# A change to a kernel

A Trainium2 kernel in Tile. Each change is traced through the code before it is run; then its result is given, and at the end why.

## The inputs

From the reference program:

~~~python
D_MODEL = 1024
BATCH = 1
SEQ = 256
DEPTH = 2
DEC_BATCH = 1
DEC_SEQ = 512
PAST_LEN = 128
A_HEADS = 4
A_HEAD_DIM = 128
A_WIDTH = A_HEADS * A_HEAD_DIM
A_CHUNK = 64
B_GROUPS = ((128, 1), (512, 4), (2048, 16))
B_HEADS_PER_GROUP = 4
B_HEADS = B_HEADS_PER_GROUP * len(B_GROUPS)
B_HEAD_DIM = 64
B_WIDTH = B_HEADS * B_HEAD_DIM
B_QBLOCK = 64
C_WIDTH = D_MODEL
CONV_WIDTH = 31
D_FF = 4 * D_MODEL
REL_BUCKETS = 32
REL_MAX_DIST = 1024
AB_IN = 5 * A_WIDTH + 3 * B_WIDTH
AB_OUT = A_WIDTH + B_WIDTH
N_AB = (DEPTH + 1) // 2
N_C = DEPTH // 2
ALPHA = (2 * DEPTH) ** 0.25
BETA = (8 * DEPTH) ** -0.25
LN_EPS = 1e-5
RMS_EPS = 1e-6
NEG_INF = -1e30
kernel_name = 'hybrid_hgrn2_dilated_conformer_encoder'
_drawn_inputs = setup_inputs
def setup_inputs(seed: int = 0) -> dict:
    key = jax.random.key(seed)
    ks = jax.random.split(key, 21)
    def nrm(k, shape, scale):
        return jax.random.normal(k, shape, jnp.float32) * scale
    return {
        'x_prompt': nrm(ks[0], (BATCH, SEQ, D_MODEL), 1.0),
        'x_sample': nrm(ks[1], (DEC_BATCH, DEC_SEQ, D_MODEL), 1.0),
        'rel_bias': nrm(ks[2], (REL_BUCKETS, B_HEADS), 0.5),
        'hgrn_lb': nrm(ks[3], (2, DEPTH + 1, A_WIDTH), 0.5),
        'w_in_ab': nrm(ks[4], (N_AB, D_MODEL, AB_IN), D_MODEL ** -0.5),
        'hgrn_norm': 1.0 + nrm(ks[5], (N_AB, A_WIDTH), 0.05),
        'w_out_ab': nrm(ks[6], (N_AB, AB_OUT, D_MODEL), BETA * AB_OUT ** -0.5),
        'w_in_c': nrm(ks[7], (N_C, D_MODEL, 2 * C_WIDTH), D_MODEL ** -0.5),
        'b_in_c': nrm(ks[8], (N_C, 2 * C_WIDTH), 0.02),
        'dw_c': nrm(ks[9], (N_C, CONV_WIDTH, C_WIDTH), CONV_WIDTH ** -0.5),
        'dw_b_c': nrm(ks[10], (N_C, C_WIDTH), 0.02),
        'cnorm_g': 1.0 + nrm(ks[11], (N_C, C_WIDTH), 0.05),
        'cnorm_b': nrm(ks[12], (N_C, C_WIDTH), 0.02),
        'w_out_c': nrm(ks[13], (N_C, C_WIDTH, D_MODEL), BETA * C_WIDTH ** -0.5),
        'b_out_c': nrm(ks[14], (N_C, D_MODEL), 0.02),
        'ln_mix_g': 1.0 + nrm(ks[15], (DEPTH, D_MODEL), 0.05),
        'ln_mix_b': nrm(ks[16], (DEPTH, D_MODEL), 0.02),
        'mlp_w1': nrm(ks[17], (DEPTH, D_MODEL, D_FF), D_MODEL ** -0.5),
        'mlp_w2': nrm(ks[18], (DEPTH, D_FF, D_MODEL), BETA * D_FF ** -0.5),
        'ln_ffn_g': 1.0 + nrm(ks[19], (DEPTH, D_MODEL), 0.05),
        'ln_ffn_b': nrm(ks[20], (DEPTH, D_MODEL), 0.02),
    }
def setup_inputs(seed=0):
    import zlib
    import numpy as np
    out = dict(_drawn_inputs(seed))
    spreads = {}
    factors = {'rel_bias': 5.792,
     'hgrn_lb': 8.0,
     'hgrn_norm': 7.854,
     'b_in_c': 8.0,
     'dw_b_c': 7.115,
     'cnorm_g': 4.397,
     'cnorm_b': 8.0,
     'b_out_c': 4.076}
    for name, (base, spread) in spreads.items():
        noise = np.random.default_rng([zlib.crc32(name.encode()), seed]).standard_normal(out[name].shape)
        drawn = base * np.exp(spread * noise) if base else spread * noise
        out[name] = __import__('jax').numpy.asarray(drawn.astype(out[name].dtype))
    for name, factor in factors.items():
        out[name] = (out[name] * factor).astype(out[name].dtype)
    return out
~~~

## The kernel

This version passes the check below. Parts that the changes do not touch are left out, as marked.

~~~python
import math
from contextlib import ExitStack
import numpy as np
import concourse.bass as bass
import concourse.tile as tile
from concourse import bacc as _bacc
from concourse import mybir
from concourse.bass_utils import run_bass_kernel_spmd
F32 = mybir.dt.float32
F32R = mybir.dt.float32r
U8 = mybir.dt.uint8
AF = mybir.ActivationFunctionType
ALU = mybir.AluOpType
AX = mybir.AxisListType
PSUM = bass.MemoryType.PSUM
DRAM = bass.MemoryType.DRAM
P = 128
D = 1024
KD = D // P
TS = 512
TP = 256
T = TS + TP
NT = T // P
DFF = 4096
DEPTH = 2
NC = 8
DEFER = 8
EARLY = 4
RAW = 3
WL = 5
WH = 5
BUFS = {"t": 13, "w": 8, "y": 1}
LOW = (500, 500)
HIGH = 3000
# ... lines 35 to 39 left out
FAST = (FAST0, FAST1, FAST2, FAST3)
SLOW = (3, 3, 3, SLOW3)
MIX = (1, 2, 2, 1, 4)
CMIX = (5,)
PT = "s"
NPOS = (0, 1)
FLIP = -1
MARK = 5
WAIT = 7
SYNC = mybir.DependencyInfo(mybir.DependencyClass.Sync, mybir.DependencyReason.DATA)
ORDER = mybir.DependencyInfo(mybir.DependencyClass.NoSync, mybir.DependencyReason.DATA)
CUT = (2, 2)
ELV = 2
LATE = (-5, -2, -1)
NORM = (60, 60)
PSB = {"g": 3, "s": 3, "c": 2}
ALPHA = (2 * DEPTH) ** 0.25
LN_EPS = 1e-5
RMS_EPS = 1e-6
NEG = -1e30
AW = 512
BW = 768
GROUPS = ((128, 1), (512, 4), (2048, 16))
BUCKETS = 32
MAXDIST = 1024
TAPS = 31
HALO = TAPS // 2
RELW = 383
UPAD = TS + TP + 3 * HALO
UOUT = TS + TP + HALO
SEG = ((0, TS), (TS, TP))
AB = {"g": 8, "e": 1, "at": 1, "qq": 1, "mv": 2, "oa": 4, "ob": 6}
LEVELS = (1, 2, 4, 8, 16, 32, 64)
def _buckets(rel):
    half = BUCKETS // 2
    exact = half // 2
    n = np.abs(rel)
    large = exact + (np.log(np.maximum(n, 1) / exact) / np.log(MAXDIST / exact) * (half - exact)).astype(np.int32)
    large = np.minimum(large, half - 1)
    return np.where(rel > 0, half, 0) + np.where(n < exact, n, large)
def _fm(w):
    n = w.shape[1] // P
    return w.reshape(KD, P, n, P).transpose(2, 1, 0, 3).reshape(n, P, D)
def _bm(w, nf):
    k = w.shape[0] // P
    q = D // nf
    n = w.shape[1] // nf
    return w.reshape(k // q, q, P, n, nf).transpose(0, 3, 2, 1, 4).reshape(k // q, n, P, D)
class Kernel:
    def __init__(self, tc, ins, outs, ctx):
        self.tc, self.nc, self.i, self.o, self.ctx = tc, tc.nc, ins, outs, ctx
        self.n = 0
        self.post = False
        self.turn = 0
        self.mark = None
        self.flight = []
        self.x = [None, None]
        self.plan = []
        self.ready = {}
        self.issued = 0
        self.taken = 0
    def name(self, s):
        self.n += 1
        return f"{s}_{self.n}"
    def pool(self, ctx, name, bufs, **kw):
        kw.setdefault("reuse_waits", "tile")
        return ctx.enter_context(self.tc.tile_pool(name=name, bufs=bufs, **kw))
    def sb(self, pool, shape, tag, dt=F32, bufs=None):
        kw = {} if bufs is None else {"bufs": bufs}
        return pool.tile(shape, dt, tag=tag, name=self.name(tag), **kw)
    def ps(self, tag):
        if tag == "s" and not self.post:
            self.turn ^= 1
            tag = "sc"[self.turn]
        return self.psum.tile([P, 512], F32, tag=tag, name=self.name(tag), bufs=PSB[tag])
    def split(self, src, hi, lo, eng=None):
        nc = self.nc
        nc.scalar.activation(hi, src, AF.Copy)
        return (eng or nc.vector).tensor_tensor(lo, src, hi.bitcast(F32), ALU.subtract)
    def advance(self, upto):
        nc = self.nc
        while self.issued < min(upto, len(self.plan)):
            key, src = self.plan[self.issued]
            raw = self.sb(self.wp, [P, D], "raw", F32, RAW)
            nc.sync.dma_start(raw, src)
            hi = self.sb(self.wp, [P, D], "wh", F32R, WH)
            lo = self.sb(self.wp, [P, D], "wl", F32R, WL)
            self.split(raw, hi, lo, nc.gpsimd if self.issued in self.onpool else None)
            self.ready[self.issued] = (key, hi, lo)
            self.issued += 1
    def unit(self, key, ahead=3):
        self.advance(self.taken + 1 + ahead)
        k, hi, lo = self.ready.pop(self.taken)
        assert k == key, (k, key)
        self.taken += 1
        return hi, lo
    def gemm_fm(self, key, ahead=3, segs=(0, 1)):
# ... lines 137 to 139 left out
        for s in segs:
            p = self.ps("g")
            (xh, xl), n = self.x[s], SEG[s][1]
            for k in range(KD):
                h = wh[:, k * P : (k + 1) * P]
                l = wl[:, k * P : (k + 1) * P]
                for j, (w, x) in enumerate(((h, xh), (h, xl), (l, xh))):
                    mm = nc.tensor.matmul(p[:, 0:n], w, x[:, k, :], start=k == 0 and j == 0,
                                          stop=k == KD - 1 and j == 2)
            out[s] = p
        return out
    def after(self, ins, mark, how=ORDER):
        self.tc.add_manual_dep(ins.ins, mark.ins.name, how, reason="the first products go first")
    def gemm_tm(self, out, lhs, rhs):
        nc = self.nc
        n = len(lhs)
        for k in range(n):
            (ah, al), (wh, wl) = lhs[k], rhs[k]
            for j, (a, w) in enumerate(((ah, wh), (ah, wl), (al, wh))):
                nc.tensor.matmul(out, a, w, start=k == 0 and j == 0, stop=k == n - 1 and j == 2)
    def bcast_load(self, pool, tag, src):
        t = self.sb(pool, [P, D], tag)
        self.nc.gpsimd.dma_start(t, src.partition_broadcast(P))
        return [t[:, 0:512], t[:, 512:D]]
    def new_x(self, segs=(0, 1)):
        for s in segs:
            self.x[s] = [self.sb(self.xp, [P, KD, SEG[s][1]], f"x{s}{n}", F32R) for n in "hl"]
    def xt(self, k, t):
        s, c = (0, t) if t < 4 else (1, t - 4)
        return tuple(a[:, k, c * P : (c + 1) * P] for a in self.x[s])
    def normalize(self, r, g, b, fast, eng, out):
# ... lines 171 to 186 left out
        else:
# ... lines 188 to 191 left out
            for q in range(2):
                nc.vector.tensor_tensor(half[q], half[q], g[q], ALU.mult)
                eng.tensor_tensor(half[q], half[q], b[q], ALU.add)
        if out is not None:
            for q in range(2):
                nc.sync.dma_start(out[:, q * 512 : (q + 1) * 512], half[q])
    def transpose_split(self, i, r):
        nc = self.nc
        for q in range(2):
            pt = self.ps(PT)
            for c in range(4):
                k = 4 * q + c
                nc.tensor.transpose(pt[:, c * P : (c + 1) * P], r[:, k * P : (k + 1) * P], self.ident)
            v = pt.rearrange("p (c t) -> p c t", c=4)
            s, c = (0, i) if i < 4 else (1, i - 4)
            self.split(v, *(a[:, 4 * q : 4 * q + 4, c * P : (c + 1) * P] for a in self.x[s]))
    def accumulate(self, rt, half, p, first):
        dst = rt[:, half * 512 : (half + 1) * 512]
        if first:
            self.nc.vector.scalar_tensor_tensor(dst, dst, ALPHA, p, ALU.mult, ALU.add)
        else:
            self.nc.vector.tensor_tensor(dst, dst, p, ALU.add)
# ... lines 214 to 230 left out
    def plan_units(self):
        i, pl = self.i, self.plan
        for g in range(3):
            for j in range(4):
                pl.append((("b", g, j), i["w_b"][4 * g + j]))
            for u in range(2):
                pl.append((("vb", g, u), i["w_vb"][u, g]))
        for u in range(4):
            pl.append((("va", u), i["w_va"][u, 0]))
        for h in range(4):
            for j in range(4):
                pl.append((("a", h, j), i["w_a"][4 * h + j]))
        for lo, hi in ((0, 3), (3, 5)):
            for half in range(2):
                for u in range(lo, hi):
                    pl.append((("oab", half, u), i["w_oab"][u, half]))
        def up(l, c, js):
            pl.extend((("w1", l, 4 * c + j), i["w1"][l, 4 * c + j]) for j in js)
        def down(l, c):
            pl.extend((("w2", l, c, half, u), i["w2"][l, 2 * c + u, half]) for half in range(2) for u in range(2))
        def pair(l, c):
            pl.extend((("w2", l, c + u // 2, half, u % 2), i["w2"][l, 2 * c + u, half]) for half in range(2)
                      for u in range(4))
        def conv_in(j):
            pl.extend((("c", j, n), i["w_c"][n * KD + j]) for n in range(2))
        def conv_out(half):
            pl.extend((("oc", half, u), i["w_oc"][u, half]) for u in range(4))
        self.onpool = set()
        win = False
        for step in self.steps():
            n0 = len(pl)
            if step[0] == "cin":
                win = True
            if step[2] == (0, 1):
                win = False
            {"up": up, "down": down, "pair": pair, "cin": conv_in, "cout": conv_out}.get(step[0], lambda *_: None)(*step[1])
            if win:
                self.onpool.update(n0 + q for q in range(len(pl) - n0))
    def steps(self):
        both, sm, pr = (0, 1), (0,), (1,)
        first = NC - DEFER
        def chain(l, chunks):
            c0, s0 = chunks[0]
            seq = [("up", (l, c0, range(4)), s0)]
            for (c, s), nxt in zip(chunks, chunks[1:] + [None]):
                if nxt:
                    seq.append(("up", (l, nxt[0], range(1)), nxt[1]))
                seq.append(("down", (l, c), s))
                if nxt:
                    seq.append(("up", (l, nxt[0], range(1, 4)), nxt[1]))
            return seq
# ... lines 282 to 285 left out
        def take(n):
            out = pieces[:n]
            del pieces[:n]
            return out
        def ln(n, s, mid):
            tiles = range(4) if s == sm else range(4, NT)
            k = CUT[n - 1] if s == sm else 0
            return [("ln", (n,), s), ("lt", (n, tiles[:k]), s)] + mid + [("lt", (n, tiles[k:]), s)]
# ... lines 294 to 322 left out
    def t(self, tag, dt=F32):
        return self.sb(self.ap, [P, T], tag, dt, AB[tag])
    def ab_consts(self):
        nc, i = self.nc, self.i
# ... lines 327 to 337 left out
        nc.vector.tensor_tensor(mx, mx, lbr[:, :, 2, :], ALU.max)
        nc.vector.tensor_tensor(lbr, lbr, mx[:, :, None, :].to_broadcast([P, 2, 3, 4]), ALU.subtract)
        nc.scalar.activation(lbr, lbr, AF.Exp)
        nc.vector.tensor_tensor(mx, lbr[:, :, 0, :], lbr[:, :, 1, :], ALU.add)
# ... lines 342 to 347 left out
    def bias_tables(self):
# ... lines 349 to 358 left out
        for g in range(3):
            p = self.ps("s")
            src = oh[:, g, 0:RELW] if g < 2 else oh2[:, 0:RELW]
            mm = nc.tensor.matmul(p[0:4, 0:RELW], rb[:, 4 * g : 4 * g + 4], src, start=True, stop=True)
            self.after(mm, self.mark, SYNC)
            row = self.sb(self.ap, [P, 2, T], "qq", bufs=AB["qq"])[0:4, 0, 0:384]
            if g < 2:
                nc.vector.tensor_tensor(row[:, 0:RELW], p[0:4, 0:RELW], bm[:, g, 0:RELW], ALU.add)
            else:
                nc.vector.tensor_copy(row[:, 0:RELW], p[0:4, 0:RELW])
            dt = self.dram.tile([4, P, RELW], F32, tag=f"bt{g}", name=f"bt{g}")
            nc.gpsimd.dma_start(dt, row[:, None, 0:RELW].to_broadcast([4, P, RELW]))
            t = self.sb(self.rp, [P, D], "r")
            w = 256 if g == 0 else 128
            shift = RELW // 2 - (64 if g == 0 else 0)
            src = bass.AP(tensor=dt.tensor, offset=dt.offset + shift, ap=[[RELW - 1, P], [P * RELW, 4], [1, w]])
            nc.gpsimd.dma_start(t[:, 0 : 4 * w].rearrange("p (h c) -> p h c", h=4), src)
            if g:
                bk = self.t("mv")[:, 0 : 2 * P].rearrange("p (a b) -> p a b", a=2)
                nc.gpsimd.dma_start(bk, i["block"][:, 2 * (g - 1) : 2 * g, :])
                v = t.rearrange("p (s h c) -> p s h c", s=2, h=4)
                nc.vector.tensor_tensor(v[:, 1], v[:, 0], bk[:, 1][:, None, :].to_broadcast([P, 4, P]), ALU.add)
                if g == 2:
                    nc.vector.tensor_tensor(v[:, 0], v[:, 0], bk[:, 0][:, None, :].to_broadcast([P, 4, P]), ALU.add)
            self.bt.append(t)
        sel = self.t("e")[0:12]
        nc.gpsimd.dma_start(sel, i["sel"].rearrange("r j p -> r (j p)"))
        self.selr = self.sb(self.ap, [P, 2, T], "qq", F32R, AB["qq"])[0:12, 0, :].rearrange("r (j p) -> r j p", j=6)
        nc.gpsimd.tensor_copy(self.selr.rearrange("r j p -> r (j p)"), sel)
    def perm(self, ap2, g, sample):
        r = GROUPS[g][1]
        return ap2.rearrange("p (r i) -> p i r", r=r)
    def nat(self, ap2, g, sample):
        r = GROUPS[g][1]
        return ap2.rearrange("p (i r) -> p i r", r=r)
    def attn_gemm(self, g):
# ... lines 395 to 410 left out
        for k in range(KD):
            h, l = us[k // 4]
            c = slice((k % 4) * 256, (k % 4 + 1) * 256)
            rhs.append((h[:, c], l[:, c]))
        v = [self.t("mv" if g else "oa") for _ in range(2)]
        for t in range(NT):
            p = self.ps("g")
            ts = slice(t * P, (t + 1) * P)
            self.gemm_tm(p[:, 0:256], [self.xt(k, t) for k in range(KD)], rhs)
            dst = v[t // 3][:, (t % 3) * 256 : (t % 3 + 1) * 256]
# ... lines 421 to 424 left out
        if g:
            r = GROUPS[g][1]
            dv = self.dram.tile([T, 256], F32, tag=f"dv{g}", name=f"dv{g}")
# ... lines 428 to 437 left out
    def attn_jobs(self, g):
        if g == 0:
            jobs = []
            for base, n in ((0, TS), (TS, TP)):
                for q in range(64, n - 64, P):
                    jobs.append(("mid", [(base + q, P, [(base + q - 64) // P, (base + q + 64) // P])]))
                jobs.append(("edge", [(base, 64, [base // P]), (base + n - 64, 64, [(base + n) // P - 1])]))
            return jobs
        return [("s" if t < 4 else "p", [(t * P, P, [t]), ((t + 1) * P, P, [t + 1])]) for t in (0, 2, 4)]
    def attention(self, g, qk, v):
        nc = self.nc
        ob = [self.t("ob"), self.t("ob")]
        for n, (kind, tiles) in enumerate(self.attn_jobs(g)):
            self.flight.append(self.attn_job(g, kind, tiles, qk, v, ob, n % 2))
            self.flight = [job for job in self.flight[::FLIP] if next(job, 0)][::FLIP]
        return ob
    def drain(self):
        while self.flight:
            self.flight = [job for job in self.flight[::FLIP] if next(job, 0)][::FLIP]
    def attn_job(self, g, kind, tiles, qk, v, ob, odd):
        nc = self.nc
        bt, scr = self.bt[g], self.scr
        rows = tiles[0][1]
        nk = len(tiles[0][2])
        nb = 2 * len(tiles)
        w = nk * P
        sbs, pts = [], []
        mx = self.sb(self.small, [P, 2, 2, 4], "mx")
        for e in range(2):
            ps = self.ps("s")
            hp = slice(64 * e, 64 * e + 64)
            sb = self.t(("e", "at")[e])[:, 0:512] if odd else self.sb(self.at, [P, 512], "sb")
            sbs.append(sb)
            for ti, (q0, _, kts) in enumerate(tiles):
                for hh in range(2):
                    c0 = (2 * ti + hh) * w
                    nc.tensor.matmul(ps[0:rows, c0 : c0 + w], qk[hh][hp, q0 : q0 + rows],
                                     qk[2 + hh][hp, kts[0] * P : kts[0] * P + w], start=True, stop=True)
            if kind == "mid":
                bias = bt.rearrange("p (h c) -> p h c", h=4)[:, e::2, :]
                ov = sb.rearrange("p (h c) -> p h c", h=2)
                nc.vector.tensor_tensor(ov, ps.rearrange("p (h c) -> p h c", h=2), bias, ALU.add)
            elif kind == "edge":
                for ti, b0 in ((0, 64), (1, 0)):
                    bias = bt.rearrange("p (h c) -> p h c", h=4)[0:64, e::2, b0 : b0 + P]
                    cs = slice(ti * 256, ti * 256 + 256)
                    nc.vector.tensor_tensor(sb[0:64, cs].rearrange("p (h c) -> p h c", h=2),
                                            ps[0:64, cs].rearrange("p (h c) -> p h c", h=2), bias, ALU.add)
            else:
                sp = 0 if kind == "s" else 1
                bias = bt.rearrange("p (s h c) -> p s h c", s=2, h=4)[:, sp, e::2, :]
                for ti in range(2):
                    cs = slice(ti * 256, ti * 256 + 256)
                    nc.vector.tensor_tensor(sb[:, cs].rearrange("p (h c) -> p h c", h=2),
                                            ps[:, cs].rearrange("p (h c) -> p h c", h=2), bias, ALU.add)
            nt = len(tiles)
            mv = mx[0:rows, 0:nt, 0, e::2]
            nc.vector.tensor_reduce(mv, sb[0:rows, 0 : nb * w].rearrange("p (t b c) -> p t b c", t=nt, b=2),
# ... lines 496 to 498 left out
            for b in range(nb):
                cs = slice(b * w, (b + 1) * w)
                nc.scalar.activation(sb[0:rows, cs], sb[0:rows, cs], AF.Exp, bias=nm[0:rows, b : b + 1],
                                     accum_out=mx[0:rows, b // 2, 1, 2 * (b % 2) + e : 2 * (b % 2) + e + 1])
        yield 1
        for e in range(2):
            sb = sbs[e]
            pt = self.ps("s")
            for b in range(4):
                nc.tensor.transpose(pt[:, b * P : b * P + rows], sb[0:rows, b * P : (b + 1) * P],
                                    self.ident[0:rows, 0:rows])
            ptsb = self.sb(self.at, [P, 512], "pt")
            src = pt.rearrange("p (b c) -> p b c", b=4)[:, :, 0:rows]
            dst = ptsb.rearrange("p (b c) -> p b c", b=4)[:, :, 0:rows]
            if e:
                nc.vector.tensor_copy(dst, src)
            else:
                nc.scalar.activation(dst, src, AF.Copy)
            pts.append(ptsb)
        yield 1
        po = self.ps("s")
        for ti, (q0, _, kts) in enumerate(tiles):
            for hh in range(2):
                for e in range(2):
                    c0 = (2 * ti + hh) * P
                    for n, kt in enumerate(kts):
                        vv = v[kt // 3][:, (kt % 3) * 256 + (2 * hh + e) * 64 :][:, 0:64]
                        b = (2 * ti + hh) * nk + n
                        nc.tensor.matmul(po[64 * e : 64 * e + 64, c0 : c0 + rows], vv,
                                         pts[e][:, b * P : b * P + rows], start=n == 0, stop=n == len(kts) - 1)
        for hh in range(2):
            if g == 0:
                for ti, (q0, _, kts) in enumerate(tiles):
                    c0 = (2 * ti + hh) * P
                    nc.vector.tensor_copy(ob[hh][:, q0 : q0 + rows], po[:, c0 : c0 + rows])
            else:
                q0 = tiles[0][0]
                r = GROUPS[g][1]
                s0, sl = (0, TS) if kind == "s" else (TS, TP)
                ln = sl // r
                r0 = (q0 - s0) // ln
                nr = 256 // ln
                dst = ob[hh][:, s0 : s0 + sl].rearrange("p (i r) -> p r i", r=r)[:, r0 : r0 + nr, :]
                src = po.rearrange("p (t h c) -> p t h c", t=2, h=2)[:, :, hh, :]
                if ln <= P:
                    per = P // ln
                    dst = dst.rearrange("p (t r) i -> p t r i", t=2)
                    src = src.rearrange("p t (r i) -> p t r i", r=per)
                    for t in range(2):
                        nc.vector.tensor_copy(dst[:, t], src[:, t])
        for ti, (q0, _, kts) in enumerate(tiles):
            src = mx[0:rows, ti].rearrange("p k h -> p (k h)")
            if g == 0:
                nc.gpsimd.dma_start(scr[q0 : q0 + rows, g], src)
            else:
                s0, sl = (0, TS) if q0 < TS else (TS, TP)
                r = GROUPS[g][1]
                ln = sl // r
                r0 = (q0 - s0) // ln
                nr = P // ln
                dst = scr[s0 : s0 + sl, g].rearrange("(i r) k -> r i k", r=r)
                nc.gpsimd.dma_start(dst[r0 : r0 + nr], src)
    def cross_group(self, obs):
        nc = self.nc
        scratch = self.t("e")
        stt = scratch[:, 0:144].rearrange("p (t g k h) -> p t g k h", t=NT, g=3, k=2)
        nc.gpsimd.dma_start(stt.rearrange("p t g k h -> p t (g k h)"),
                            self.scr.rearrange("(t p) g k -> p t (g k)", p=P))
        m = lambda g: stt[:, :, g, 0, :]
        d = lambda g: stt[:, :, g, 1, :]
        mx = scratch[:, 144:168].rearrange("p (t h) -> p t h", t=NT)
        z = scratch[:, 168:192].rearrange("p (t h) -> p t h", t=NT)
        c = scratch[:, 192:264].rearrange("p (t g h) -> p t g h", t=NT, g=3)
        nc.vector.tensor_tensor(mx, m(0), m(1), ALU.max)
        nc.vector.tensor_tensor(mx, mx, m(2), ALU.max)
        for g in range(3):
            nc.vector.tensor_tensor(c[:, :, g, :], m(g), mx, ALU.subtract)
        nc.scalar.activation(c, c, AF.Exp)
        for g in range(3):
            nc.vector.tensor_tensor(d(g), d(g), c[:, :, g, :], ALU.mult)
        nc.vector.tensor_tensor(z, d(0), d(1), ALU.add)
        nc.vector.tensor_tensor(z, z, d(2), ALU.add)
        nc.vector.reciprocal(z, z)
        for g in range(3):
            nc.vector.tensor_tensor(c[:, :, g, :], c[:, :, g, :], z, ALU.mult)
        rh, rl = (self.t("mv", F32R)[0:12] for _ in range(2))
        for lo, hi in ((0, 4), (4, 6)):
            pr = self.ps("s")
            for t in range(lo, hi):
                nc.tensor.transpose(pr[0:12, (t - lo) * P : (t - lo + 1) * P],
                                    c[:, t].rearrange("p g h -> p (g h)"), self.ident)
            cs = slice(lo * P, hi * P)
            self.split(pr[0:12, 0 : (hi - lo) * P], rh[:, cs], rl[:, cs])
        for j in range(6):
            for c0, w in ((0, TS), (TS, TP)):
                pb = self.ps("s")
                for n, rows in enumerate((rh, rl)):
                    nc.tensor.matmul(pb[:, 0:w], self.selr[:, j, :], rows[:, c0 : c0 + w], start=n == 0, stop=n == 1)
                o = obs[j // 2][j % 2][:, c0 : c0 + w]
                nc.vector.tensor_tensor(o, o, pb[:, 0:w], ALU.mult)
    def v_gemm(self):
        nc = self.nc
        us = [self.unit(("va", u), 0) for u in range(4)]
        rhs = []
        for k in range(KD):
            h, l = us[k // 2]
            c = slice((k % 2) * 512, (k % 2 + 1) * 512)
            rhs.append((h[:, c], l[:, c]))
        v = [self.sb(self.rp, [P, D], "r") for _ in range(3)]
        for t in range(NT):
            p = self.ps("g")
            ts = slice(t * P, (t + 1) * P)
            self.gemm_tm(p, [self.xt(k, t) for k in range(KD)], rhs)
            dst = v[t // 2][:, (t % 2) * 512 : (t % 2 + 1) * 512]
            if t % 2:
                nc.vector.tensor_copy(dst, p)
            else:
                nc.scalar.activation(dst, p, AF.Copy)
        return v
    def hgrn_gemm(self, h):
        nc = self.nc
        segs = ((0, 0, TS), (1, TS, TP))
        pq = self.gemm_fm(("a", h, 0))
        qs = self.t("g")
        for s, c0, w in segs:
            cs = slice(c0, c0 + w)
            nc.scalar.activation(qs[:, cs], pq[s][:, 0:w], AF.Sigmoid)
            nc.vector.tensor_tensor(qs[:, cs], qs[:, cs], pq[s][:, 0:w], ALU.mult)
        ks, fs = [], []
        for d in range(2):
            pz = self.gemm_fm(("a", h, 1 + d))
            f, k = self.t("g"), self.t("g")
            for s, c0, w in segs:
                cs = slice(c0, c0 + w)
                nc.scalar.activation(f[:, cs], pz[s][:, 0:w], AF.Sigmoid)
                nc.scalar.activation(k[:, cs], pz[s][:, 0:w], AF.Sigmoid, scale=-1.0)
            nc.gpsimd.tensor_scalar(f, f, self.omlb[:, d, h : h + 1], self.lb[:, d, h : h + 1], ALU.mult, ALU.add)
            nc.vector.tensor_scalar_mul(k, k, self.omlb[:, d, h : h + 1])
            fs.append(f)
            ks.append(k)
        pg = self.gemm_fm(("a", h, 3))
        gs = self.t("g")
        for s, c0, w in segs:
            cs = slice(c0, c0 + w)
            nc.scalar.activation(gs[:, cs], pg[s][:, 0:w], AF.Sigmoid)
            nc.vector.scalar_tensor_tensor(gs[:, cs], pg[s][:, 0:w], self.gn[:, h : h + 1], gs[:, cs], ALU.mult,
                                           ALU.mult)
        return qs, ks, fs, gs
    def hgrn(self, h, qs, ks, fs, gs, v):
        nc = self.nc
        vt = lambda c: v[c // 2][:, (c % 2) * 512 + h * P : (c % 2) * 512 + (h + 1) * P]
        segs = ((0, 4), (4, 6))
        e = self.t("e")
        nc.gpsimd.tensor_tensor(e, ks[0], ks[1], ALU.add)
        nc.gpsimd.tensor_tensor(e, e, qs, ALU.mult)
        at = self.t("at")
        atv = at.rearrange("p (c t) -> p c t", t=P)
        pd = self.ps("s")
        for c in range(NT):
            nc.tensor.matmul(pd[:, c : c + 1], e[:, c * P : (c + 1) * P], self.ones[:, 0:1], start=True, stop=True)
        nc.vector.tensor_tensor(atv, self.ident[:, None, :].to_broadcast([P, NT, P]),
                                pd[:, 0:NT].unsqueeze(2).to_broadcast([P, NT, P]), ALU.mult)
        sv = lambda ap, s: ap.rearrange("p (n two s) -> p n two s", two=2, s=s)
        qq = self.sb(self.ap, [P, 2, T], "qq", bufs=AB["qq"])
        qp = [qq[:, 1, :], qq[:, 0, :]]
        for d in range(2):
            nc.vector.tensor_tensor(qp[d], qs, fs[d], ALU.mult)
        tot = list(fs)
        def advance(s, d):
            eng = nc.vector if d == 0 else nc.gpsimd
            n = T // (2 * s)
            tv = tot[d].rearrange("p (n two) -> p n two", two=2)
            qh, kh = 1 - d, d
            qv, kv = sv(qp[d], s)[:, :, qh, :], sv(ks[d], s)[:, :, kh, :]
            eng.tensor_tensor(qv, qv, tv[:, :, kh : kh + 1].to_broadcast([P, n, s]), ALU.mult)
            eng.tensor_tensor(kv, kv, tv[:, :, qh : qh + 1].to_broadcast([P, n, s]), ALU.mult)
            eng.tensor_tensor(tv[:, :, 0], tv[:, :, 0], tv[:, :, 1], ALU.mult)
            tot[d] = tv[:, :, 0]
        ptop = None
        for li, s in enumerate(LEVELS):
            low = s < 16
            if low:
                kc = self.t("e" if s == ELV else "mv")
                for d in range(2):
                    nc.scalar.activation(sv(kc, s)[:, :, d, :], sv(ks[d], s)[:, :, d, :], AF.Copy)
            for seg, (lo, hi) in enumerate(segs):
                if low or ptop is None or len(ptop) < 2:
                    pl = self.ps("s")
                    if not low:
                        ptop = (ptop or []) + [pl]
                else:
                    pl = ptop[seg]
                for c in range(lo, hi):
                    cc = slice(c * P, (c + 1) * P)
                    po = pl[:, (c - lo) * P : (c - lo + 1) * P]
                    if low:
                        rhs = bass.AP(tensor=qq.tensor, offset=qq.offset + c * P,
                                      ap=[qq.ap[0], [2 * s, P // (2 * s)], [T + s, 2], [1, s]])
                        nc.tensor.matmul(po, kc[:, cc], rhs, start=True, stop=True)
                        continue
                    for d in range(2):
                        qh = 1 - d
                        if s == 16:
                            for b in range(4):
                                rr = slice(32 * b, 32 * b + 32)
                                tt = slice(32 * b + 16 * qh, 32 * b + 16 * qh + 16)
                                nc.tensor.matmul(po[rr, tt], ks[d][:, cc][:, rr], qp[d][:, cc][:, tt],
                                                 start=True, stop=True)
                        else:
                            for b in range(P // (2 * s)):
                                rr = slice(2 * s * b + s * d, 2 * s * b + s * d + s)
                                tt = slice(2 * s * b + s * qh, 2 * s * b + s * qh + s)
                                nc.tensor.matmul(po[rr, tt], ks[d][:, cc][:, rr], qp[d][:, cc][:, tt],
                                                 start=True, stop=True)
                if low or s == 64:
                    m = self.mask[:, min(li, 4), :][:, None, :].to_broadcast([P, hi - lo, P])
                    nc.vector.copy_predicated(atv[:, lo:hi, :], m,
                                              pl[:, 0 : (hi - lo) * P].rearrange("p (c t) -> p c t", t=P))
            for d in range(2):
                advance(s, d)
        need = ((0, 1, 2, 4), (3, 2, 1, 5))
        states = []
        for d in range(2):
            pk = self.ps("s")
            for j, c in enumerate(need[d]):
                nc.tensor.transpose(pk[:, j * P : (j + 1) * P], ks[d][:, c * P : (c + 1) * P], self.ident)
            kt = self.sb(self.at, [P, 4, P], "sb")
            nc.scalar.activation(kt.rearrange("p a b -> p (a b)"), pk, AF.Copy)
            pv = self.ps("s")
            for j, c in enumerate(need[d]):
                nc.tensor.matmul(pv[:, j * P : (j + 1) * P], kt[:, j, :], vt(c), start=True, stop=True)
            st = self.sb(self.at, [P, 4, P], "pt")
            nc.vector.tensor_copy(st[:, 0, :], pv[:, 0:P])
            nc.vector.tensor_copy(st[:, 3, :], pv[:, 3 * P : 4 * P])
            for j in (1, 2):
                c = need[d][j]
                nc.vector.scalar_tensor_tensor(st[:, j, :], st[:, j - 1, :], tot[d][:, c : c + 1],
                                               pv[:, j * P : (j + 1) * P], ALU.mult, ALU.add)
            states.append(st)
        src = ({1: 0, 2: 1, 3: 2, 5: 3}, {2: 0, 1: 1, 0: 2, 4: 3})
        po = [self.ps("s"), self.ps("s")]
        sq = self.t("e")
        for seg, (lo, hi) in enumerate(segs):
            for c in range(lo, hi):
                cc = slice(c * P, (c + 1) * P)
                mm = [(at[:, cc], vt(c))]
                for d in range(2):
                    if c in src[d]:
                        mm.append((qp[d][:, cc], states[d][:, src[d][c], :]))
                for n, (l, r) in enumerate(mm):
                    nc.tensor.matmul(po[seg][:, (c - lo) * P : (c - lo + 1) * P], l, r, start=n == 0,
                                     stop=n == len(mm) - 1)
            nc.scalar.activation(sq[:, lo * P : hi * P], po[seg][:, 0 : (hi - lo) * P], AF.Square)
        rs = self.sb(self.small, [P, NT], "rms")
        nc.vector.tensor_reduce(rs, sq.rearrange("p (c t) -> p c t", t=P), axis=AX.X, op=ALU.add)
        nc.scalar.activation(rs, rs, AF.Sqrt, bias=self.rms_eps, scale=1.0 / P)
        nc.vector.reciprocal(rs, rs)
        on = self.t("e")
        onv = on.rearrange("p (c t) -> p c t", t=P)
        o = self.t("oa")
        for seg, (lo, hi) in enumerate(segs):
            w = (hi - lo) * P
            cs = slice(lo * P, hi * P)
            nc.vector.tensor_tensor(onv[:, lo:hi, :], po[seg][:, 0:w].rearrange("p (c t) -> p c t", t=P),
                                    rs[:, lo:hi].unsqueeze(2).to_broadcast([P, hi - lo, P]), ALU.mult)
            pt = self.ps("s")
            for c in range(lo, hi):
                nc.tensor.transpose(pt[:, (c - lo) * P : (c - lo + 1) * P], onv[:, c, :], self.ident)
            nc.vector.tensor_tensor(o[:, cs], pt[:, 0:w], gs[:, cs], ALU.mult)
        return o
    def ab_layer(self):
        nc = self.nc
        with ExitStack() as ctx:
            self.ap = self.pool(ctx, "ab", 1)
            self.at = self.pool(ctx, "attn", 2)
            self.abc = self.pool(ctx, "abc", 1)
            self.scr = self.dram.tile([T, 3, 8], F32, tag="scr", name="scr")
            self.load_x()
            self.bias_tables()
            obs = []
            for g in range(3):
                qk, v = self.attn_gemm(g)
                obs.append(self.attention(g, qk, v))
            self.drain()
            self.cross_group(obs)
            self.ab_consts()
            v = self.v_gemm()
            oa = []
            for h in range(4):
                oa.append(self.hgrn(h, *self.hgrn_gemm(h), v))
            self.r = []
            for t in range(NT):
                rt = self.sb(self.rp, [P, D], "r")
                nc.scalar.dma_start(rt, self.i["x"][t * P : (t + 1) * P, :])
                self.r.append(rt)
            self.new_x()
            src = [obs[j // 2][j % 2] for j in range(6)] + oa
            hl = []
            for k in range(10):
                if k < KD:
                    hl.append([(self.x[s][0][:, k, :], self.x[s][1][:, k, :]) for s in range(2)])
                else:
                    h, l = self.t("g", F32R), self.t("g", F32R)
                    hl.append([(h[:, c0 : c0 + w], l[:, c0 : c0 + w]) for c0, w in SEG])
            def lhs(k, t):
                s, c = (0, t) if t < 4 else (1, t - 4)
                return tuple(a[:, c * P : (c + 1) * P] for a in hl[k][s])
            for lo, hi in ((0, 3), (3, 5)):
                for k in range(2 * lo, 2 * hi):
                    for s, (c0, w) in enumerate(SEG):
                        self.split(src[k][:, c0 : c0 + w], *hl[k][s])
                ks = range(2 * lo, 2 * hi)
                def one(t, half, rhs):
                    p = self.ps("g")
                    self.gemm_tm(p, [lhs(k, t) for k in ks], rhs)
                    self.accumulate(self.r[t], half, p, lo == 0)
                if lo == 0:
                    for half in range(2):
                        rhs = self.cols([self.unit(("oab", half, u), 2) for u in range(lo, hi)])
                        for t in range(NT):
                            one(t, half, rhs)
                else:
                    rhs = [self.cols([self.unit(("oab", half, u), 0) for u in range(lo, hi)]) for half in range(2)]
                    for t in range(NT):
                        for half in range(2):
                            one(t, half, rhs[half])
            g, b = [], []
            for n, (lst, tag) in enumerate(((g, "sb"), (b, "pt"))):
                for q in range(2):
                    lst.append(self.sb(self.at, [P, 512], tag))
                    nc.gpsimd.dma_start(lst[q], self.i["ln0"][n, q * 512 : (q + 1) * 512].partition_broadcast(P))
            self.lnp = {0: (g, b)}
            for s in range(2):
                self.do_ln(0, (s,))
                self.do_lt(0, range(4) if s == 0 else range(4, NT), (s,))
    def cols(self, us):
        return [(h[:, q * 512 : (q + 1) * 512], l[:, q * 512 : (q + 1) * 512]) for h, l in us for q in range(2)]
    def seg(self, s, dt=F32, tag="t"):
        return self.sb(self.ap, [P, SEG[s][1]], f"{tag}{s}", dt, BUFS[tag])
    def do_ln(self, n, segs):
        nc = self.nc
        if n not in self.lnp:
            self.lnp[n] = [self.bcast_load(self.lp, t, self.i[f"ln{n}"][q]) for q, t in enumerate(("lg", "lb"))]
        g, b = self.lnp[n]
        tiles = [t for t in range(NT) if int(t >= 4) in segs]
        for t in tiles:
            out = self.o["y"][t * P : (t + 1) * P, :] if n == 3 else None
            self.normalize(self.r[t], g, b, t in FAST[n], nc.gpsimd if t < SLOW[n] else nc.vector, out)
    def do_lt(self, n, tiles, segs):
        if tiles and tiles[0] in (0, 4):
            self.new_x(segs)
        for t in tiles:
            self.transpose_split(t, self.r[t])
        if n == 1:
            for t in tiles:
                for q in range(2):
                    rq = self.r[t][:, q * 512 : (q + 1) * 512]
                    self.nc.vector.scalar_tensor_tensor(rq, rq, ALPHA, self.bo[q], ALU.mult, ALU.add)
    def do_up(self, l, c, js, segs):
        nc = self.nc
        for j in js:
            ps = self.gemm_fm(("w1", l, 4 * c + j), segs=segs)
            for s in segs:
                w = SEG[s][1]
                rl = self.seg(s)[:, 0:w]
                tag = "w" if l == 0 and segs == (1,) and c % 2 == 0 else "t"
                hi, lo = self.seg(s, F32R, tag)[:, 0:w], self.seg(s, F32R, tag)[:, 0:w]
                nc.scalar.activation(rl, ps[s][:, 0:w], AF.Relu)
                nc.scalar.activation(hi, rl, AF.Square)
# ... lines 868 to 873 left out
        def one(t, half, rhs):
            s, q = (0, t) if t < 4 else (1, t - 4)
            p = self.ps("s")
            self.gemm_tm(p, [(hi[:, q * P : (q + 1) * P], lo[:, q * P : (q + 1) * P]) for hi, lo in h[s]], rhs)
            self.accumulate(self.r[t], half, p, c == 0)
# ... lines 879 to 889 left out
    def do_pair(self, l, c, segs):
# ... lines 891 to 893 left out
        for half in range(2):
            ps = [self.ps("s") for _ in tiles]
            for u in range(4):
                w = self.cols([self.unit(("w2", l, c + u // 2, half, u % 2), 3)])
                for q, p in enumerate(ps):
                    for k in range(2):
                        hi, lo = (a[:, q * P : (q + 1) * P] for a in h[2 * u + k])
                        for j, (x, y) in enumerate(((hi, w[k][0]), (hi, w[k][1]), (lo, w[k][0]))):
                            self.nc.tensor.matmul(p, x, y, start=u == 0 and k == 0 and j == 0,
                                                  stop=u == 3 and k == 1 and j == 2)
            for t, p in zip(tiles, ps):
                self.accumulate(self.r[t], half, p, c == 0)
    def do_cin(self, j, segs):
# ... lines 907 to 910 left out
        pg = self.gemm_fm(("c", j, 1), segs=segs)[s]
        u = self.seg(s)
        sg = self.seg(s)[:, 0:w]
        with self.tc.high_priority(HIGH):
            nc.scalar.activation(sg, pg[:, 0:w], AF.Sigmoid, bias=vec[:, j, 32:33])
# ... lines 916 to 923 left out
    def conv_tile(self, j, s, u):
        nc, vec = self.nc, self.vec
        w = SEG[s][1]
        acc = self.ps("c")[:, 0:w]
        wt = self.seg(s, tag="w")
        taps = sorted(range(TAPS), key=lambda t: (t == HALO + 1) - (t == HALO))
        for t in taps:
# ... lines 931 to 944 left out
        else:
            t = self.seg(s, tag="y") if j == 1 else self.ssum[s]
            nc.vector.tensor_tensor(t, self.ssum[s], wt, ALU.add)
            self.ssum[s] = t
        self.ws[s].append(wt)
    def do_center(self, segs):
# ... lines 951 to 954 left out
        mean = self.ps("c")[:, 0:w]
        nc.tensor.matmul(mean, self.dinv, self.ssum[s], start=True, stop=True)
        acc = [None, None]
        for j in range(KD):
            wt = self.ws[s][j]
            nc.vector.tensor_tensor(wt, wt, mean, ALU.subtract)
            sq = self.seg(s)
            nc.scalar.activation(sq, wt, AF.Square)
            q = j % 2
            if acc[q] is None:
                acc[q] = sq
            else:
                (nc.gpsimd, nc.vector)[q].tensor_tensor(acc[q], acc[q], sq, ALU.add)
        self.sq[s] = acc
    def do_norm(self, segs):
# ... lines 970 to 975 left out
        for c in range(n):
            for q in range(2):
                nc.tensor.matmul(p1[:, c : c + 1], acc[q][:, c * P : (c + 1) * P], self.ones[:, 0:1], start=q == 0,
                                 stop=q == 1)
        sd = self.sb(self.small, [P, 4], "csd")[:, 0:n]
        rs = self.sb(self.small, [P, 4], "crs")[:, 0:n]
        nc.scalar.activation(sd, p1[:, 0:n], AF.Sqrt, bias=self.ln_eps, scale=1.0 / D)
        nc.vector.reciprocal(rs, sd)
        dg = self.seg(s)
        nc.vector.tensor_tensor(dg.rearrange("p (c t) -> p c t", t=P), self.ident[:, None, :].to_broadcast([P, n, P]),
                                rs.unsqueeze(2).to_broadcast([P, n, P]), ALU.mult)
        rb = self.ps("c")[:, 0:w]
        nc.tensor.matmul(rb, self.ones, dg, start=True, stop=True)
        self.new_x((s,))
        with self.tc.high_priority(-NORM[s]):
            self.channel_silu(s, rb)
    def channel_silu(self, s, rb):
        nc, vec = self.nc, self.vec
        for j in range(KD):
            wt = self.ws[s][j]
            nc.vector.tensor_tensor(wt, wt, rb, ALU.mult)
            sg = self.seg(s)
            nc.scalar.activation(sg, wt, AF.Sigmoid, bias=vec[:, j, 35:36], scale=vec[:, j, 34:35])
            nc.vector.tensor_scalar(wt, wt, vec[:, j, 34:35], vec[:, j, 35:36], ALU.mult, ALU.add)
            nc.vector.tensor_tensor(wt, wt, sg, ALU.mult)
            self.split(wt, self.x[s][0][:, j, :], self.x[s][1][:, j, :])
    def do_cout(self, half, segs):
        (s,) = segs
        rhs = self.cols([self.unit(("oc", half, u), 1) for u in range(4)])
        for t in range(4) if s == 0 else range(4, NT):
            p = self.ps("s")
            self.gemm_tm(p, [self.xt(k, t) for k in range(KD)], rhs)
            self.accumulate(self.r[t], half, p, False)
    def main(self):
        self.setup()
        self.plan_units()
        self.psum = self.pool(self.ctx, "psum", 1, space=PSUM)
        self.ab_layer()
        self.post = True
        with ExitStack() as ctx:
            self.ap = self.pool(ctx, "post", 1)
            self.lp = self.pool(ctx, "lnp", 1)
            self.hs, self.pend = {}, []
            self.ssum, self.ws, self.sq = [None, None], [[], []], [None, None]
            self.vec = self.sb(self.lp, [P, KD, 37], "vec")
            self.nc.gpsimd.dma_start(self.vec, self.i["vecC"])
# ... lines 1022 to 1026 left out
def build(tc, ins, outs):
    with ExitStack() as ctx:
        Kernel(tc, ins, outs, ctx).main()
def layout(x_prompt, x_sample, rel_bias, hgrn_lb, w_in_ab, hgrn_norm, w_out_ab, w_in_c, b_in_c, dw_c, dw_b_c, cnorm_g,
# ... lines 1031 to 1057 left out
    for n, ln in enumerate((128, 64, 32, 16)):
        block[:, n, :] = np.where(idx[:, None] // ln == idx[None, :] // ln, 0.0, NEG)
    lmask = np.zeros((P, 5, P), np.float32)
    for n, s in enumerate((1, 2, 4, 8)):
        lmask[:, n, :] = (idx[:, None] // (2 * s) == idx[None, :] // (2 * s)) & (idx[:, None] // s != idx[None, :] // s)
    lmask[:, 4, :] = idx[:, None] // 16 != idx[None, :] // 16
    sel = np.zeros((12, 6, P), np.float32)
    for j in range(6):
        sel[2 * j, j, 0:64] = 1.0
        sel[2 * j + 1, j, 64:128] = 1.0
    vec = np.concatenate([
        a["dw_c"][0].T, a["b_in_c"][0].reshape(2, D).T, a["dw_b_c"][0][:, None], a["cnorm_g"][0][:, None],
        a["cnorm_b"][0][:, None], np.zeros((D, 1), np.float32)], 1)
    out = {
        "x": x,
# ... lines 1073 to 1099 left out
def kernel(**inputs):
    arrays = layout(**inputs)
    nc = _bacc.Bacc("TRN2", target_bir_lowering=False, num_devices=1)
    ins = {k: nc.dram_tensor(k, v.shape, mybir.dt.from_np(v.dtype), kind="ExternalInput").ap()
           for k, v in arrays.items()}
    outs = {"y": nc.dram_tensor("y", (T, D), F32, kind="ExternalOutput").ap()}
    with tile.TileContext(nc) as tc:
        build(tc, ins, outs)
    r = run_bass_kernel_spmd(nc, [arrays], core_ids=[0])
    y = np.asarray(r.results[0]["y"])
    return y[None, TS:], y[None, :TS]
~~~

## The check

Each version is built for the chip and then run in the instruction-level simulator with its race detector on. The run must end, and the outputs must be finite and agree with the reference within bounds. A version can fail by a data race, a semaphore race, a deadlock, NaN or inf, wrong values, a read of memory that it has not written, or a refusal by the build. The simulator fills memory that was never written with NaN and refuses most reads of bytes that still belong to an earlier tile. Tile gives a tile its slot at its first write; tiles of one tag take their slots in the order in which the code first writes them, while other ready work may be reordered; a deadlock over slots is found when the kernel is built.

## Change 1, to the kernel above

~~~diff
--- before.py
+++ after.py
@@ -692,9 +692,11 @@
                     cc = slice(c * P, (c + 1) * P)
                     po = pl[:, (c - lo) * P : (c - lo + 1) * P]
                     if low:
-                        rhs = bass.AP(tensor=qq.tensor, offset=qq.offset + c * P,
-                                      ap=[qq.ap[0], [2 * s, P // (2 * s)], [T + s, 2], [1, s]])
-                        nc.tensor.matmul(po, kc[:, cc], rhs, start=True, stop=True)
+                        for b in range(P // 32):
+                            rr = slice(32 * b, 32 * b + 32)
+                            rhs = bass.AP(tensor=qq.tensor, offset=qq.offset + c * P + 32 * b,
+                                          ap=[qq.ap[0], [2 * s, 16 // s], [T + s, 2], [1, s]])
+                            nc.tensor.matmul(po[rr, rr], kc[:, cc][:, rr], rhs, start=True, stop=True)
                         continue
                     for d in range(2):
                         qh = 1 - d
~~~

### Trace

1. The diff has one hunk, in `hgrn`, in the `if low:` branch (s = 1, 2, 4, 8). One matmul into the 128×128 block `po` becomes four matmuls into the diagonal blocks `po[rr, rr]`, with 32 columns of `kc[:, cc]` as stationary operand and a hand-built `rhs` over `qq` at `c * P + 32 * b` with group count `16 // s`. It touches the PSUM tile `pl` (`self.ps("s")`, tags "s" and "c" in turn), reads `kc` (tags "e", "mv") and `qq`, and adds no tile or semaphore.

2. Does `rhs` have 32 columns inside `qq`? The free dims give `(16 // s) * 2 * s`: s=1 gives 16·2·1, s=2 8·2·2, s=4 4·2·4, s=8 2·2·8, each 32. The row of `qq` holds 2·768 = 1536 elements. For c=5, b=3, s=8 the start is 736 and the last element is 736 + 16 + 776 + 7 = 1535. For s=1 it is 736 + 30 + 769 = 1535. Both stay in the row, and both planes are written by `tensor_tensor(qp[d], qs, fs[d], ALU.mult)` before the loop.

3. Do the diagonal values match the old ones? Old column 2s·g + s·j + i read `qq` at c·P + 2s·g + j(T+s) + i. Since 2s divides 32, block b starts at group 16b/s, whose offset is 32b. For s=4, b=2 that is group 8, offset 64, equal to `32 * b`. Row m of the output comes from column m of `kc[:, cc]`, and `rr` picks the same columns. Each diagonal block equals the old one.

4. Are the operands legal? The contraction stays over 128 partitions, starting at partition 0 for both SBUF operands. The outputs start at partitions 0, 32, 64, 96. The Trainium skill, "TensorE: Matmul & The Clock Gate", states that a column tile's position is the output's start partition, one of 0/32/64/96, which these meet. All four use the same row position, so the conflict between row tiles in one bank does not arise. Neighbouring TensorE instructions are matmuls, which that page says complete in program order.

5. Does `start=True` on each matmul spoil another? The Trainium skill, "PSUM — Partial Sum Buffer", says a first matmul clears the written-bits, not the data, over the bank on the quadrants it writes, and that region bytes it does not write keep their old data. For c=0 then c=1, b=0, the second clears quadrant 0's bits while c=0's data in columns 0–31 remains. No matmul here accumulates, so the cleared bits harm nothing.

6. What is now written in `pl`? For seg 0, c=0: partitions 0–31 columns 0–31, 32–63 columns 32–63, 64–95 columns 64–95, 96–127 columns 96–127. For c=2 the same blocks shift by 256 columns, for c=3 by 384. Each partition gets 4·32 = 128 of 512 columns. For seg 1, c=4 and 5, each partition gets 64 of 256. When `low` holds, `pl = self.ps("s")` is a fresh tile on every trip, so the other three quarters have no writer under this name.

7. Who reads them? `if low or s == 64:` runs `copy_predicated(atv[:, lo:hi, :], m, pl[:, 0 : (hi - lo) * P]...)`. Its source pattern covers all 128 partitions and all 512 columns for seg 0. On h=0, s=1, seg 0 it names partition 0, column 32, which no matmul wrote into this tile. The slot was used earlier: tag "s" has 3 slots and "c" has 2, and `attn_job`, `cross_group` and `pd` have cycled through them, with full 512-column score tiles. Those bytes still belong to an earlier tile, and the simulator refuses such a read.

8. Does the mask save the values? `lmask[:, n, :]` is true only where row and column share a group of 2s ≤ 16, which lies inside a diagonal 32-block. The stale bytes would never be copied into `atv`. The mask gates the write, however; the operand still names every byte.

9. The s=64 read of `ptop` has unwritten bytes too in the passing version: s=16 writes the diagonal 32-blocks in full (b=0: rows 0–31, columns 16–31 for d=0, 0–15 for d=1). s=32 writes rows 0–31 × columns 32–63, rows 32–63 × 0–31, and likewise for 64–127. s=64 writes rows 0–63 × 64–127 and rows 64–127 × 0–63. That corrects the opening claim: together they cover all 128×128, so the passing version reads no unwritten byte there. The load of `self.mask` in `ab_consts` is left out.

10. Removed waits: the single matmul's dependencies on `kc`, `qq` and the slot pass to the four new ones, which read the same tiles; Tile orders `copy_predicated` after them and `advance` after their reads of `qq`.

11. Forecast: shapes, positions and selected values hold (steps 2–5, 8), so the build should succeed. The first fault, on every schedule, is the full-width `copy_predicated` read at h=0, s=1, seg 0 of off-diagonal PSUM bytes that belong to an earlier tile. The expected failure is a refused read.

Verdict before the run: it reads memory that it has not written, or goes out of bounds (chance of passing: 7 in 100).

### Result

The version read memory that it had not written, or went out of bounds.

~~~text
RuntimeError: Attempt to read data for psum tensor c_387_2670 (id: 135) accessed memory that's potentially conflicting with
  - c_307_2099 (line 114, 
~~~

## Trying a fix

Step 7 names the fault. `c_387` fits a `pl` of tag "c", and `c_307` an earlier tile of that tag; the cut message names no reading line. The `copy_predicated` after `if low or s == 64:` must read only the four `po[rr, rr]` blocks at low levels.

~~~diff
--- before.py
+++ after.py
@@ -714,7 +714,10 @@
                                                  start=True, stop=True)
                 if low or s == 64:
-                    m = self.mask[:, min(li, 4), :][:, None, :].to_broadcast([P, hi - lo, P])
-                    nc.vector.copy_predicated(atv[:, lo:hi, :], m,
-                                              pl[:, 0 : (hi - lo) * P].rearrange("p (c t) -> p c t", t=P))
+                    plv = pl[:, 0 : (hi - lo) * P].rearrange("p (c t) -> p c t", t=P)
+                    bw = 32 if low else P
+                    for b in range(P // bw):
+                        rr = slice(bw * b, bw * b + bw)
+                        m = self.mask[rr, min(li, 4), rr][:, None, :].to_broadcast([bw, hi - lo, bw])
+                        nc.vector.copy_predicated(atv[rr, lo:hi, rr], m, plv[rr, :, rr])
             for d in range(2):
                 advance(s, d)
~~~

At each low level the four copies name exactly the blocks that the four matmuls wrote. The masks of s = 1 to 8 are false outside them, so `atv` gets the same values; s = 64 keeps one full copy. Output, mask and source start at the same partition, 0, 32, 64 or 96. The new risk is a refusal of the smaller three-dimensional patterns, which is unlikely. No tile is added, so slots and space stay as they were. Chance of passing: 91 in 100.

The patched version passed the check.

The pass confirms that reading only the written blocks ends the refusal, and that the build accepts the 32-partition copies; the patched version was not run on a chip. The patch cures the fault and keeps all four matmuls. It gives up the single copy: each low level now takes four per segment. The forecast's statement on the masks guesses that the left-out load of `self.mask` fills it from `lmask`.

## Why change 1 failed

The deciding rule is the simulator's, shown by the message: most reads of bytes that still belong to an earlier tile are refused under the new tile's name, and `copy_predicated`'s is one of them. In the passing kernel the copy was protected by `nc.tensor.matmul(po, kc[:, cc], rhs, start=True, stop=True)`, which filled each whole block before it was read.

If `self.mask` holds `lmask`, only the checker objects: the low planes select pairs within groups of 2s ≤ 16, all inside the written diagonal blocks. The patch then changes which bytes are read, not which values are kept. Change 1 was not run on a chip either.

The trace in hindsight. The forecast of a refused read was right. Steps 6 and 7 decided it: 128 of 512 columns written per partition in a fresh `pl`, against a full-width source operand.

Step 9 opens falsely with "has unwritten bytes too in the passing version"; the writes at s = 16, 32 and 64 cover all 128×128, as the step then recounts itself.

The refusal, with the pass once only the copy's operands were narrowed, bears out step 8's point that a masked operand still counts as read in the simulator. The pass of the patched version, which keeps the four matmuls, bears out that the build accepts the column tiles of step 4 and that the selected values are right, as steps 3 and 8 hold. Step 8 rested on `self.mask` holding `lmask`, whose load is left out. The exact trip in step 11 (h=0, s=1, seg 0) is likely, but the message does not name it.

To carry over. When a write is narrowed to only part of a fresh tile, compare the written region with the full access pattern of every reader. A masked copy still names the bytes it discards, and the simulator refuses them if they belong to an earlier tile.
